# A change to a kernel

A Trainium2 kernel in raw Bass. Each change is traced through the code before it is run; then its result is given, and at the end why.

## The inputs

From the reference program:

~~~python
D_MODEL = 1024
BATCH = 1
SEQ = 1024
DEPTH = 1
N_Q_HEADS = 8
N_KV_HEADS = 2
HEAD_DIM = 64
WINDOW = 128
ATTN_BLOCK = WINDOW
ROPE_THETA = 10000.0
MLSTM_HEADS = 4
MLSTM_HEAD_DIM = 128
MLSTM_CHUNK = 64
CONV_WIDTH = 4
D_FF = -(-8 * D_MODEL // (3 * 256)) * 256
NORM_EPS = 1e-6
ATTN_Q_WIDTH = N_Q_HEADS * HEAD_DIM
ATTN_KV_WIDTH = N_KV_HEADS * HEAD_DIM
MLSTM_WIDTH = MLSTM_HEADS * MLSTM_HEAD_DIM
IN_SPLIT_SIZES = (ATTN_Q_WIDTH, ATTN_KV_WIDTH, ATTN_KV_WIDTH,
                  MLSTM_WIDTH, MLSTM_WIDTH, MLSTM_WIDTH, MLSTM_WIDTH,
                  MLSTM_HEADS, MLSTM_HEADS, D_MODEL, D_MODEL)
IN_WIDTH = sum(IN_SPLIT_SIZES)
RET_HEADS = 8
DSA_HEADS = 8
RET_WIDTH = RET_HEADS * HEAD_DIM
DSA_WIDTH = DSA_HEADS * HEAD_DIM
MIX_WIDTH = RET_WIDTH + DSA_WIDTH
IDX_HEADS = 8
IDX_DIM = 64
TOPK_MAX = 256
RET_CHUNK = 128
Q_BLOCK = 128
D_FF_2 = 2816
CONV_WIDTH_2 = 3
EPS = 1e-6
_drawn_inputs = setup_inputs
def setup_inputs(seed=0):
    out = dict(first_inputs(seed))
    for name, value in second_inputs(seed + 1).items():
        if name != "x":
            out[name + "_2"] = value
    return out
def setup_inputs(seed=0):
    import zlib
    import numpy as np
    out = dict(_drawn_inputs(seed))
    spreads = {}
    factors = {'conv_b': 8.0,
     'attn_sinks': 7.722,
     'mix_norm_post_2': 4.027,
     'ffn_norm_pre_2': 3.753,
     'ffn_norm_post_2': 5.511,
     'conv_b_2': 7.57}
    for name, (base, spread) in spreads.items():
        noise = np.random.default_rng([zlib.crc32(name.encode()), seed]).standard_normal(out[name].shape)
        drawn = base * np.exp(spread * noise) if base else spread * noise
        out[name] = __import__('jax').numpy.asarray(drawn.astype(out[name].dtype))
    for name, factor in factors.items():
        out[name] = (out[name] * factor).astype(out[name].dtype)
    return out
~~~

## The kernel

This version passes the check below. Parts that the changes do not touch are left out, as marked.

~~~python
import itertools
import numpy as np
from contextlib import ExitStack
import concourse.bass as bass
from concourse import mybir
F32 = mybir.dt.float32
R32 = mybir.dt.float32r
I32 = mybir.dt.int32
ALU = mybir.AluOpType
ACT = mybir.ActivationFunctionType
AX = mybir.AxisListType
P = 128
SEQ = 1024
D = 1024
TB = SEQ // P
# ... lines 16 to 19 left out
QH, KVH, HD = 8, 2, 64
MH, MD = 4, 128
# ... lines 22 to 26 left out
RH = 8
# ... lines 28 to 33 left out
        self.eng, self.sem, self.base, self.k, self.i, self.per = eng, sem, 0, 0, None, 0
# ... lines 35 to 45 left out
        at = self.base + self.k
# ... lines 47 to 51 left out
    def sem(self, name):
        self.n += 1
        self.sems.append(self.nc.alloc_semaphore(name=f"{name}_{self.n}"))
        return self.sems[-1]
# ... lines 56 to 59 left out
    def lay(self, kb, name, shape, dt=F32):
        self.n += 1
        return self.nc.alloc_sbuf_tensor_at(f"sb_{name}_{self.n}", shape, dt, offset=self.base + int(kb * 1024))
    def sb(self, scope, name, shape, dt=F32):
        at = self.cursor
# ... lines 65 to 70 left out
    core.cursor = min(core.cursor, at)
# ... lines 72 to 76 left out
class Halves:
# ... lines 78 to 80 left out
    def half(self, k, hf):
# ... lines 82 to 88 left out
def copy(nc, out, x, cst):
    one = cst["ones"][:, 0:1]
    one = one if len(x.shape) == 2 else one.unsqueeze(2)
    return nc.gpsimd.tensor_tensor(out, x, one.to_broadcast(list(x.shape)), ALU.mult)
def in_chunks(eng, round_, chain=None, per=0):
# ... lines 94 to 100 left out
class Opening:
# ... lines 102 to 104 left out
        self.core, self.nc, self.loads, self.rest = core, core.nc, loads, rest
        self.modc, self.cst, self.col, self.hm_gain, self.h, self.ms, self.angles = modc, cst, col, hm_gain, h, ms, angles
        lay = core.lay
# ... lines 108 to 130 left out
        for dst, src in self.loads:
# ... lines 132 to 142 left out
        for dst, src in self.rest:
            sp.dma_start(dst, src).then_inc(self.rest_got, 16)
        sp.wait_ge(self.rest_got, 16 * len(self.rest))
    def tensor(self, pe):
        nc, ps = self.nc, self.core.ps
# ... lines 148 to 154 left out
                    last = nc.tensor.transpose(ps[:, 2 + n % 6, t * P:(t + 1) * P], self.x[hf][:, t, n % KD * P:(n % KD + 1) * P], self.cst["ident"])
                last.then_inc(self.turned, 1)
        def sums(j):
# ... lines 158 to 171 left out
        nc, modc, ps, col = self.nc, self.modc, self.core.ps, self.col
        chain = Chain(dve, self.own)
# ... lines 174 to 207 left out
    def scalar(self, act, split):
# ... lines 209 to 218 left out
        def keep(hf):
            for n in range(hf * KD, hf * KD + KD):
                act.wait_ge(self.turned, n + 1)
                nc.scalar.activation(self.part(n)[0], self.core.ps[:, 2 + n % 6, :], ACT.Copy).then_inc(self.kept, 1)
# ... lines 223 to 233 left out
    def gpsimd(self, pool):
        nc, ms, rs = self.nc, self.ms, self.rs
        pool.wait_ge(self.const_got, 16 * len(self.loads))
        for half in range(2):
            at = slice(4 * half, 4 * half + 4)
            pool.wait_ge(self.squared, 4 * half + 4)
            nc.gpsimd.tensor_scalar(rs[:, at], ms[:, at], EPS, 1.0, ALU.add, ALU.mult).then_inc(self.root, 1)
            pool.wait_ge(self.root, 2 * half + 1)
# ... lines 242 to 248 left out
        for m, n in enumerate(self.POOLED):
            x, part = self.part(n)
            k = n % KD
            pool.wait_ge(self.kept, n + 1)
# ... lines 253 to 259 left out
        self.core, self.wt, self.acc, self.modc, self.cst, self.col = core, wt, acc, modc, cst, col
# ... lines 261 to 297 left out
class Angles:
    def __init__(self, core, scope, cst, pos, cos, sin, zeros):
        self.nc, self.cst, self.pos, self.cos, self.sin, self.zeros = core.nc, cst, pos, cos, sin, zeros
# ... lines 301 to 327 left out
    def sines(self, act):
        act.wait_ge(self.reduced, 1)
        for half in range(2):
            part = slice(half * HD // 2, (half + 1) * HD // 2)
            self.nc.scalar.activation(self.cos[:, :, part], self.rest[:, 0], ACT.Sin).then_inc(self.waves, 1)
            self.nc.scalar.activation(self.sin[:, :, part], self.rest[:, 1], ACT.Sin, scale=(-1.0, 1.0)[half]).then_inc(self.waves, 1)
# ... lines 334 to 514 left out
        self.core, self.nc, self.raw, self.w, self.src, self.h = core, core.nc, raw, w, src, h
# ... lines 516 to 528 left out
class Gates:
    def __init__(self, core, places, if_rows, b_i, b_f, cst, lane, b, gcol, dec, v_ones):
        self.core, self.nc, self.cst, self.if_rows, self.b_i, self.b_f = core, core.nc, cst, if_rows, b_i, b_f
# ... lines 532 to 534 left out
        small = core.lay(places[5], "gate_small", [MH, 3 * TB])
        self.mprev, self.last_less, self.dec_row = (small[:, n * TB:(n + 1) * TB] for n in range(3))
        (self.turned, self.abs_ready, self.exp_out, self.ln_done, self.rows_ready, self.exp_done, self.g_turned) = (core.sem(n) for n in (
# ... lines 538 to 546 left out
    def turn_out(self, pe):
        pe.wait_ge(self.exp_done, 4)
# ... lines 549 to 587 left out
        for q, at in enumerate(LANES):
# ... lines 589 to 597 left out
    def exps(self, act):
        nc, lane = self.nc, self.lane
        act.wait_ge(self.rows_ready, 1)
        nc.scalar.activation(lane[LANES[1]:LANES[1] + MH, :], self.f_row[:, :], ACT.Exp).then_inc(self.exp_done, 1)
        nc.scalar.activation(lane[LANES[2]:LANES[2] + MH, :], self.logf[:, :], ACT.Exp).then_inc(self.exp_done, 1)
        nc.scalar.activation(lane[LANES[3]:LANES[3] + MH, :], self.a_row[:, :], ACT.Exp).then_inc(self.exp_done, 1)
        nc.scalar.activation(self.dec_row, self.dec_row, ACT.Exp).then_inc(self.exp_done, 1)
def window_phase(core, at, h, wv, qT, kT, v, sink, yaT, taps, conv_bias, qkT, soT, gates_of, cst):
    nc, lay = core.nc, core.lay
# ... lines 607 to 612 left out
    pT, ob = lay(at["pT"], "probs_T", [P, 2, 4, P]), lay(at["pT"] + 4, "out_rows", [P, 8, HD])
    masks = lay(at["mask"], "masks", [P, 2, 2 * P])
    small = lay(at["mask"] + 2, "small", [P, 6, 2, 4])
    mx, neg, sd, es, den, part = (small[:, n] for n in range(6))
    gates = gates_of()
    w_got = [core.sem("w_got0"), core.sem("w_got1")]
    (mm_done, base_done, taps_done, silu_done, o_done, hi_done, split_done, s_done, s_read, neg_ready, sunk, exp_done, t_done, t_out_act, t_out_dve,
     pv_done, o_read, ot_done, ya_out, own, passed) = (core.sem(n) for n in (
        "tile_done", "base_done", "taps_done", "silu_done", "o_done", "hi_done", "split_done", "s_done", "s_read", "neg_ready", "sunk", "exp_done",
        "t_done", "t_out_act", "t_out_dve", "pv_done", "o_read", "ot_done", "ya_out", "own", "passed"))
    ps = lambda j: core.ps[:, 2 * j:2 * j + 2, :].rearrange("p b n -> p (b n)")
    column = lambda m: OFF_MQK + m * P if m < n_qk else OFF_MO + (m - n_qk) * P if m < M else OFF_GA
    with nc.Block() as block:
# ... lines 626 to 641 left out
        def _(pe):
# ... lines 643 to 656 left out
            def scores(u):
# ... lines 658 to 665 left out
                last.then_inc(s_done, 1)
            def turn(u):
                pe.wait_ge(exp_done, 5 * u + 5)
# ... lines 669 to 674 left out
                        last = nc.tensor.transpose(core.ps[:, 6 + c, j * P:(j + 1) * P], pr[:, u % 2, j, c * P:(c + 1) * P], cst["ident"])
                last.then_inc(t_done, 1)
            def outputs(u):
                n, g = u // 2, u % 2
                pe.wait_ge(t_out_act, u + 1)
                pe.wait_ge(t_out_dve, u + 1)
# ... lines 681 to 684 left out
                last.then_inc(pv_done, 1)
            def turn_outputs(n):
                pe.wait_ge(o_read, 2 * n + 2)
                for j in range(4):
                    last = nc.tensor.transpose(core.ps[:, 7, j * P:(j + 1) * P], ob[:, 2 * j:2 * j + 2, :], cst["ident"])
                last.then_inc(ot_done, 1)
# ... lines 691 to 714 left out
        def _(dve):
# ... lines 716 to 720 left out
            def maximum(u):
                n, g = u // 2, u % 2
                dve.wait_ge(s_done, u + 1)
                if u >= 2:
                    dve.wait_ge(exp_done, 5 * u - 5)
# ... lines 726 to 731 left out
                nc.vector.tensor_scalar(neg[:, g], mx[:, g], -1.0, None, ALU.mult).then_inc(neg_ready, 1)
                nc.vector.tensor_tensor(sd[:, g], sink[:, g], mx[:, g], ALU.subtract).then_inc(sunk, 1)
            def turned_out(u):
                dve.wait_ge(t_done, u + 1)
                nc.vector.tensor_copy(pT[:, 1], core.ps[:, 7, :]).then_inc(t_out_dve, 1)
                g = u % 2
                dve.wait_ge(exp_done, 5 * u + 5)
                chain(nc.vector.tensor_tensor(den[:, g], den[:, g], es[:, g], ALU.add))
                chain(nc.vector.reciprocal(part[:, g], den[:, g]))
            def scaled(u):
                n, g = u // 2, u % 2
                dve.wait_ge(pv_done, u + 1)
                if n:
                    dve.wait_ge(ot_done, n)
                o = ob[:, 4 * g:4 * g + 4, :].rearrange("p (q a) e -> p a q e", q=2)
                src = core.ps[:, 6, 0:4 * HD].rearrange("p (a q e) -> p a q e", a=2, q=2)
                r = part[:, g].rearrange("p (a q) -> p a q", a=2).unsqueeze(3).to_broadcast([P, 2, 2, HD])
                nc.vector.tensor_tensor(o, src, r, ALU.mult).then_inc(o_read, 1)
# ... lines 750 to 770 left out
        def _(act):
            def exponents(u):
                g = u % 2
                act.wait_ge(neg_ready, u + 1)
                if u >= 2:
                    act.wait_ge(t_done, u - 1)
                    act.wait_ge(o_read, u - 1)
                for j in range(4):
                    nc.scalar.activation(pr[:, g, j], sc[:, g, j], ACT.Exp, bias=neg[:, g, j:j + 1],
                                         accum_out=den[:, g, j:j + 1]).then_inc(exp_done, 1)
                act.wait_ge(sunk, u + 1)
                nc.scalar.activation(es[:, g], sd[:, g], ACT.Exp).then_inc(exp_done, 1)
            def turned_out(u):
                act.wait_ge(t_done, u + 1)
                if u:
                    act.wait_ge(pv_done, u)
                nc.scalar.activation(pT[:, 0], core.ps[:, 6, :], ACT.Copy).then_inc(t_out_act, 1)
            def outputs(n):
                act.wait_ge(ot_done, n + 1)
# ... lines 790 to 826 left out
def recurrent_phase(core, at, h, wv, wba, wbm, qT, kT, v, R, gcol, dec, yaT, soT, w_norm, ya, ym, mT, spill, next_w, cst):
    nc, lay = core.nc, core.lay
# ... lines 829 to 837 left out
    den = lay(at["work"] + 12.125, "den", [P, MH])
    sq, small = lay(at["sq"], "square", [P, MH, MD]), lay(at["sq"] + 2, "head_sums", [P, 2, MH])
# ... lines 840 to 854 left out
    with nc.Block() as block:
# ... lines 856 to 893 left out
        def _(pool):
# ... lines 895 to 907 left out
            def root(n):
                pool.wait_ge(sums, n + 1)
# ... lines 910 to 925 left out
        def _(pe):
# ... lines 927 to 937 left out
            def opening(n):
# ... lines 939 to 950 left out
                last.then_inc(s_done, 1)
# ... lines 952 to 954 left out
                    last = nc.tensor.transpose(core.ps[:, 4, hd * MD:(hd + 1) * MD], kT[:, hd, n * L:(n + 1) * L], cst["ident"])
# ... lines 956 to 982 left out
                    last = nc.tensor.transpose(core.ps[:, 2, hd * MD:(hd + 1) * MD], v[:, n, hd, 0:MD], cst["ident"])
# ... lines 984 to 1013 left out
        def _(dve):
# ... lines 1015 to 1024 left out
            def weighted(n):
                dve.wait_ge(s_done, n + 1)
# ... lines 1027 to 1053 left out
            def centre(n):
                chain(nc.vector.reduce_sum(mean, hrow(n), AX.X))
                chain(nc.vector.tensor_scalar(mean, mean, 1.0 / MD, None, ALU.mult))
                nc.vector.tensor_tensor(hrow(n), hrow(n), mean.unsqueeze(2).to_broadcast([P, MH, MD]), ALU.subtract).then_inc(centred, 1)
            def variance(n):
# ... lines 1059 to 1062 left out
                nc.vector.tensor_scalar(var, var, 1.0 / MD, EPS, ALU.mult, ALU.add).then_inc(sums, 1)
            def normed(n):
                dve.wait_ge(rooted, n + 1)
                dve.wait_ge(centred, n + 1)
                nc.vector.tensor_tensor(hrow(n), hrow(n), var.unsqueeze(2).to_broadcast([P, MH, MD]), ALU.mult).then_inc(rows_ready, 1)
# ... lines 1068 to 1116 left out
        def _(act):
# ... lines 1118 to 1142 left out
            def square(n):
                act.wait_ge(centred, n + 1)
                if n:
                    act.wait_ge(sums, n)
# ... lines 1147 to 1171 left out
class Up:
    CONV, UNITS = 2, 2
    def __init__(self, core, at, h, wg, wu, spill, late, next_w, conv=None):
        self.core, self.nc, self.h, self.sources, self.spill, self.late, self.conv = core, core.nc, h, (wg, wu), spill, late, conv
        base, more_at = at
        lay = core.lay
# ... lines 1178 to 1187 left out
        self.sums = [Pair(lay(base + a, f"h_sum_hi{n}", [P, 4, HALF], R32), lay(base + a + 8, f"h_sum_lo{n}", [P, 4, HALF], R32))
                     for n, a in enumerate((0, 32, 48))]
# ... lines 1190 to 1288 left out
        at = i * 14 + (7 * s + p + 1)
        pool.wait_ge(self.pair_hi, at)
        a, b, op = self.factors(s, p)
        src = a if op is None else self.tmp[:, (5 * s + p) % 2, :].rearrange("p (k c) -> p k c", c=P)
        self.nc.gpsimd.tensor_tensor(self.wp.lo[:, p], src, self.wp.hi[:, p].bitcast(F32), ALU.subtract).then_inc(self.pair_lo, 1)
    def pool(self, pool, closing, following):
# ... lines 1295 to 1302 left out
        nc.gpsimd.tensor_scalar(self.units[:, 0], closing.cst["ident"], 1.0, 0.0, ALU.mult, ALU.add)
        nc.gpsimd.tensor_scalar(self.units[:, 1], closing.cst["ident"], -1.0, 0.0, ALU.mult, ALU.add).then_inc(self.units_made, 1)
# ... lines 1305 to 1337 left out
        nc, core, h = self.nc, self.core, self.h
# ... lines 1339 to 1542 left out
        chain = Chain(dve, self.own)
# ... lines 1544 to 1556 left out
        def old(i, j, before=lambda: None):
# ... lines 1558 to 1651 left out
class Closing:
    BANKS = [0, 1, 2, 3, 4, 5, 6, 7, 0, 1, 2, 3, 6, 7, 1, 3]
    def __init__(self, core, at, tile, kt, wv, gain, mix, x_dram, out_dram, cst, h=None, h_gain=None, h_shift=None, late_banks=(5, 7, 1, 3), first=(), acts=None, before=None):
        self.core, self.nc, self.tile, self.kt, self.wv, self.gain, self.mix = core, core.nc, tile, kt, wv, gain, mix
        self.x_dram, self.out_dram, self.cst, self.h, self.h_gain, self.h_shift = x_dram, out_dram, cst, h, h_gain, h_shift
        lay = core.lay
# ... lines 1658 to 1660 left out
        self.late_banks, self.first, self.acts, self.before = late_banks, first, acts, before
# ... lines 1662 to 1666 left out
        small = lay(at["small"] + 2, "sums", [P, 5 * TB])
# ... lines 1668 to 1720 left out
        src, a, raw, w = self.parts(u)
# ... lines 1722 to 1738 left out
        src, a, raw, w = self.parts(u)
# ... lines 1740 to 1742 left out
        src, a, raw, w = self.parts(u)
# ... lines 1744 to 1786 left out
    def store(self, sp, half):
        for t in range(4 * half, 4 * half + 4):
            sp.wait_ge(self.x_done, t + 1)
            sp.dma_start(self.out_dram[0, t * P:(t + 1) * P, :], self.mix[:, t, :]).then_inc(self.stored[half], 16)
# ... lines 1791 to 1835 left out
    def turn_bank(self, n):
        return 4 + n % 2 if n < KD else self.late_banks[n % len(self.late_banks)]
    def turn(self, pe, n):
        half, ring = (0, 2) if n < KD else (1, len(self.late_banks))
        if n % KD == 0:
            pe.wait_ge(self.y_ready, 4 * half + 4)
# ... lines 1842 to 1873 left out
    def diagonals(self, pool):
        wide = [P, KD, P]
        self.nc.gpsimd.tensor_tensor(self.diag[:, :].rearrange("p (k c) -> p k c", c=P), self.cst["ident"].unsqueeze(1).to_broadcast(wide),
                                     self.gain.unsqueeze(2).to_broadcast(wide), ALU.mult).then_inc(self.diag_ready, 1)
# ... lines 1878 to 1885 left out
                nc.vector.tensor_scalar(self.mix[:, 0, k * P:(k + 1) * P], self.cst["ident"], self.gain[:, k:k + 1], None,
                                        ALU.mult).then_inc(self.diag_ready, 1)
# ... lines 1888 to 1923 left out
    def square(self, act, i):
# ... lines 1925 to 1928 left out
        self.nc.scalar.activation(self.junk[:, 0:HALF], self.core.ps[:, self.BANKS[i], :], ACT.Square, scale=D ** -0.5,
                                  accum_out=self.ssq[:, t, c:c + 1]).then_inc(self.squared, 1)
    def new_square(self, act, t):
        act.wait_ge(self.x_done, t + 1)
        act.wait_ge(self.squared, self.new_square_no(t) - 1)
        self.nc.scalar.activation(self.junk[:, :], self.mix[:, t, :], ACT.Square, scale=D ** -0.5,
                                  accum_out=self.ms[:, t:t + 1]).then_inc(self.squared, 1)
# ... lines 1936 to 1978 left out
    def norm_roots(self, pool, chain, half):
        nc, at = self.nc, slice(4 * half, 4 * half + 4)
        pool.wait_ge(self.squared, self.new_square_no(4 * half + 3))
        chain(nc.gpsimd.tensor_scalar(self.rs2[:, at], self.ms[:, at], EPS, 1.0, ALU.add, ALU.mult))
        nc.gpsimd.tensor_tensor(self.rs2[:, at], self.rs2[:, at], self.cst["minus_half"][:, 0:4], ALU.pow).then_inc(self.rooted, 1)
    def high(self, pool, n):
        pool.wait_ge(self.val_ready, n + 1)
        self.nc.gpsimd.tensor_scalar(self.h.half(n % KD, n // KD).hi, self.value(n), 1.0, 0.0, ALU.mult, ALU.add).then_inc(self.hi_made, 1)
    def pool(self, pool, ahead=None):
        kt = self.kt
        chain = Chain(pool, self.summed)
# ... lines 1990 to 2065 left out
def scores_phase(core, stage, closing, h, wv, base, tables, tables_dram, cos, sin, cst, k_hi, k_lo, av, iw, bias, first_raw, first_w):
    nc, lay = core.nc, core.lay
# ... lines 2068 to 2083 left out
    bank = lambda n: (0, 2, 1)[n % 3]
# ... lines 2085 to 2088 left out
    turn_bank = lambda m: (3, 4, 5)[m % 3] if m < 12 else 3
# ... lines 2090 to 2098 left out
    with nc.Block() as block:
# ... lines 2100 to 2123 left out
        def _(pe):
# ... lines 2125 to 2158 left out
                        last = nc.tensor.transpose(core.ps[:, at, j * P:(j + 1) * P], rs[:, t % 2, j * P:(j + 1) * P], cst["ident"])
# ... lines 2160 to 2162 left out
                        last = nc.tensor.transpose(core.ps[:, at, q * P:(q + 1) * P], q_rows[:, 4 * a + q, :, :].bitcast(F32), cst["ident"])
                last.then_inc(turned, 1)
            def unit(n):
# ... lines 2166 to 2178 left out
                last.then_inc(s_done, 1)
# ... lines 2180 to 2331 left out
        def _(act):
# ... lines 2333 to 2355 left out
            def copies(t):
                n = number[S_, t]
                act.wait_ge(dve_read, n + 1)
                nc.scalar.activation(av[:, t, :], core.ps[:, bank(n), HD:2 * HD], ACT.Copy).then_inc(act_read, 1)
                nc.scalar.activation(iw[:, t, :], core.ps[:, bank(n), 3 * HD:WS], ACT.Copy, scale=TINY).then_inc(act_read, 1)
            def relu(n):
                t, q = units[n]
                act.wait_ge(s_done, n + 1)
# ... lines 2364 to 2439 left out
class TopK:
    def __init__(self, core, scope, bias, tops):
        self.core, self.nc, self.bias, self.tops = core, core.nc, bias, tops
# ... lines 2443 to 2446 left out
        at = core.cursor
# ... lines 2448 to 2471 left out
    def cut_rows(self, act):
        for j in range(NP_):
            act.wait_ge(self.signed, j + 1)
            high = self.rows(j).bitcast(mybir.dt.bfloat16).rearrange("p (n two) -> p n two", two=2)[:, :, 1:2]
            self.nc.scalar.activation(mask_of(self.tops, j).unsqueeze(2), high, ACT.Copy).then_inc(self.cut, 1)
    def compared(self, j, n):
        return mask_of(self.tops, j) if n < TOP_STEPS else self.rows(j)
    def compare(self, dve, chain, n, group):
        nc, at, cols = self.nc, self.value(self.cand), slice(group.start, group.stop)
# ... lines 2481 to 2485 left out
        for j in group:
            if j not in SUMMED:
                chain.note(nc.vector.tensor_scalar(mask_of(self.masks, j), self.compared(j, n), at[:, j:j + 1], 0.0, ALU.is_ge, ALU.add,
                                                   accum_out=self.cnt[:, j:j + 1]))
        if n < BITS - 1:
            chain.note(nc.vector.tensor_scalar(self.later[:, cols], self.cand[:, cols], 1 << (BITS - 2 - n), None, ALU.bitwise_or))
    def count(self, act, n):
        for m, j in enumerate(SUMMED):
# ... lines 2494 to 2496 left out
            self.nc.scalar.activation(mask_of(self.masks, j), mask_of(self.masks, j), ACT.Copy,
                                      accum_out=self.cnt[:, j:j + 1]).then_inc(self.counted, 1)
# ... lines 2499 to 2515 left out
    def sum_above(self, act, j):
        act.wait_ge(self.above, j + 1)
        self.nc.scalar.activation(self.span(self.gt, j), self.span(self.gt, j), ACT.Copy, accum_out=self.cnt[:, j:j + 1]).then_inc(self.summed, 1)
# ... lines 2519 to 2532 left out
class Retention:
    def __init__(self, core, scope, mixT, qT, v_d, k_d, kr, vr, gr, sw, cst):
        self.core, self.nc, self.cst, self.mixT, self.qT = core, core.nc, cst, mixT, qT
# ... lines 2536 to 2555 left out
    def turn_keys(self, pe, r):
        pe.wait_ge(self.kr_got[r % 2], 16 * (r // 2 + 1))
        for j in range(4):
            last = self.nc.tensor.transpose(self.core.ps[:, 3, j * P:(j + 1) * P], self.kr[:, r % 2, j * P:(j + 1) * P], self.cst["ident"])
        return last
    def scores(self, pe, r, turn_out, keys_at):
# ... lines 2562 to 2567 left out
        last.then_inc(self.s_done, 1)
    def outputs(self, pe, r):
        nc, ps, vr = self.nc, self.core.ps, self.heads(self.vr[:, r % 2, :])
# ... lines 2571 to 2586 left out
    def turn_outputs(self, pe, r):
        pe.wait_ge(self.rows_ready, r + 1)
        for j in range(4):
            last = self.nc.tensor.transpose(self.core.ps[:, 3, j * P:(j + 1) * P], self.gr[r % 3][:, j * P:(j + 1) * P], self.cst["ident"])
        return last
    def decays(self, pool, r, turned, keys_at):
# ... lines 2593 to 2595 left out
        nc.gpsimd.tensor_tensor(kr, kr, self.cst["ret_zeta"].unsqueeze(2).to_broadcast([P, RH, HD]), ALU.mult).then_inc(self.kz_done, 1)
# ... lines 2597 to 2600 left out
    def age(self, pool, r):
        pool.wait_ge(self.o_done, r + 1)
        state = self.state[:, :, :, :].rearrange("p j a e -> p j (a e)")
        self.nc.gpsimd.tensor_tensor(state, state, self.cst["ret_chunk"].unsqueeze(2).to_broadcast([P, 4, P]), ALU.mult).then_inc(self.aged, 1)
# ... lines 2605 to 2611 left out
        src = self.core.ps[:, 3, :].rearrange("p (j c) -> p j c", c=P)
        return self.nc.scalar.activation(self.kc[:, :, :], src, ACT.Copy)
    def outputs_out(self, r):
        src = self.core.ps[:, 3, :].rearrange("p (j c) -> p j c", c=P)
# ... lines 2616 to 2624 left out
    def decay(self, dve, r):
        dve.wait_ge(self.s_done, r + 1)
# ... lines 2627 to 2641 left out
    def scaled(self, dve, r):
        gr = self.heads(self.gr[r % 3][:, :])
        dve.wait_ge(self.root, 2 * r + 2)
        dve.wait_ge(self.o_read, r + 1)
        self.nc.vector.tensor_tensor(gr, gr, self.ms[:, r % 2, :].unsqueeze(2).to_broadcast([P, RH, HD]), ALU.mult).then_inc(self.rows_ready, 1)
Q_, K_, V_, G_, A_ = range(5)
STEPS = [max(n - 1, 0) for n in range(4 * TB)] + [BITS] * 11
class Sparse:
    def __init__(self, core, at, small_at, q_tiles, k_parts, av, bias, attT, cst, marked):
# ... lines 2651 to 2675 stand in the diff
            q = self.q_tiles[t][:, u % RH, :]
            nc.tensor.matmul(out, q, self.k_parts.hi[:, at:to], start=True, stop=False)
            last = nc.tensor.matmul(out, q, self.k_parts.lo[:, at:to], start=False, stop=True)
        last.then_inc(self.s_done, 1)
    def turn(self, pe, u):
        t = u // RH
        pe.wait_ge(self.exp_done, u + 1)
        if u:
            pe.wait_ge(self.t_out_act, u if u < 23 or u >= 4 * RH else u - 1)
        if u == 4 * RH:
            pe.wait_ge(self.s_free, u)
        elif u > 4 * RH:
            pe.wait_ge(self.t_out_dve, u - 4 * RH)
# ... lines 2689 to 2717 stand in the diff
        if u % RH == 0 and t >= PICKED[0]:
            dve.wait_ge(self.marked, 2 * (t - PICKED[0] + 1))
        bank = self.score_bank(u)
        src = self.core.ps[:, bank:bank + 2, :].rearrange("p b n -> p (b n)")[:, 0:SPAN[t]] if t >= 4 else self.core.ps[:, bank, 0:SPAN[t]]
        chain(nc.vector.tensor_tensor_reduce(self.sc[:, j, 0:SPAN[t]], src, self.bias[:, AT[t]:AT[t] + SPAN[t]], HD ** -0.5, -3.0e38,
                                             ALU.add, ALU.max, accum_out=self.mx[:, j:j + 1]))
        dve.sem_inc(self.s_free, 1)
        nc.vector.tensor_scalar(self.neg[:, j:j + 1], self.mx[:, j:j + 1], -1.0, None, ALU.mult).then_inc(self.neg_ready, 1)
# ... lines 2726 to 2772 stand in the diff
    items = [(c, t) for c in range(5) for t in range(TB)]
    N = len(items)
    W = 512
    with ExitStack() as scope:
# ... lines 2777 to 2781 left out
        att = sparse_of(top.marked)
        bank = lambda n: n % 3 if n < A_ * TB else n % 2
# ... lines 2784 to 2818 left out
        with nc.Block() as block:
# ... lines 2820 to 2851 left out
            def _(pe):
# ... lines 2853 to 2862 left out
                def turn_rows(n):
                    c, t = items[n]
                    pe.wait_ge(rr_ready, roped[n + 1])
                    for j in range(4):
                        last = nc.tensor.transpose(core.ps[:, 3, j * P:(j + 1) * P], rr[:, rows_no[n] % 2, j * P:(j + 1) * P], cst["ident"])
                    return last
# ... lines 2869 to 2878 left out
                def attending(n, t):
# ... lines 2880 to 2882 left out
                    for k in range(KD):
                        if k == (7 if t == 2 else 5):
                            turn_parts(t - 2)
                        if t == 4 and k == 0:
# ... lines 2887 to 2891 left out
                            att.scores(pe, 0)
                            att.scores(pe, 1)
# ... lines 2894 to 2896 left out
                def unit(u):
# ... lines 2898 to 2904 left out
                    att.head(pe, u)
# ... lines 2906 to 2919 left out
                for n, (c, t) in enumerate(items):
# ... lines 2921 to 2969 left out
                    elif c == Q_ and t == 2:
                        steps(n, 0, 4)
                        turn_rows(0).then_inc(turned, 1)
# ... lines 2973 to 2977 left out
                    if n > 1 and items[n - 1][0] == Q_:
                        turn_free(items[n - 1])
                        turn_rows(n - 1).then_inc(turned, 1)
                for u in range(LATE, TB * RH):
                    unit(u)
                    if u in (16, 20):
# ... lines 2984 to 2993 stand in the diff
                ret.begin(dve, chain)
                top.begin(dve, chain)
                def rope(n):
# ... lines 2997 to 3003 left out
                    co = cos[:, t:t + 1, :].to_broadcast([P, RH, HD])
                    lo = sin[:, t:t + 1, 0:HD // 2].to_broadcast([P, RH, HD // 2])
                    hi = sin[:, t:t + 1, HD // 2:HD].to_broadcast([P, RH, HD // 2])
# ... lines 3007 to 3017 left out
                for n in range(N + 1):
# ... lines 3019 to 3028 left out
                    if n == A_ * TB + 4:
                        att.maximum(dve, chain, 0)
                        att.maximum(dve, chain, 1)
# ... lines 3032 to 3036 left out
                    if 0 <= r < TB:
                        ret.scaled(dve, r)
                    j = n - A_ * TB - 1
                    first, second = EARLY[j + 1] if j + 1 in EARLY else ((), ())
                    for u in first[0:1]:
                        att.rows_of(dve, chain, u)
                    if j in range(NP_):
                        top.add_up(dve, chain, j)
                    for u in first[1:]:
                        att.rows_of(dve, chain, u)
                    if j in range(NP_):
                        top.choose(dve, chain, j)
                    for u in second[0:1]:
                        att.rows_of(dve, chain, u)
                    if j == -1:
                        dve.wait_ge(turned, place[G_, TB - 3] + 1)
                    if j + 1 in range(NP_):
                        top.above_at(dve, chain, j + 1)
                    for u in second[1:]:
# ... lines 3056 to 3062 stand in the diff
                    pool.wait_ge(dve_read, roped[n + 1])
                    a = rr[:, rows_no[n] % 2, :]
                    nc.gpsimd.tensor_tensor(a, a, turned_by[:, :], ALU.add).then_inc(rr_ready, 1)
# ... lines 3066 to 3093 left out
                    if t < TB:
                        pool.wait_ge(q_hi, t + 1)
                        nc.gpsimd.tensor_tensor(q_rows[:, :, 1, :], rr[:, (rows_no[n - 1]) % 2, :].rearrange("p (h e) -> p h e", e=HD),
                                                q_rows[:, :, 0, :].bitcast(F32), ALU.subtract).then_inc(q_lo, 1)
# ... lines 3098 to 3103 stand in the diff
                def highs(c, first, last):
                    for k in range(first, last):
                        n = c * KD + k
                        act.wait_ge(raw_got[n % 4], 16 * (n // 4 + n % 4 // 2))
# ... lines 3108 to 3112 left out
                def rows_out(n):
                    c, t = items[n]
                    turn_done(items[n])
                    nc.scalar.activation(ret.qT[:, t // 4, :, t % 4 * P:(t % 4 + 1) * P], core.ps[:, 3, :].rearrange("p (j q) -> p j q", q=P),
                                         ACT.Copy).then_inc(turn_out, 1)
# ... lines 3118 to 3135 left out
                for n in range(N):
# ... lines 3137 to 3168 left out
                    if 0 < n <= N and items[n - 1][0] == Q_:
                        rows_out(n - 1)
                    first, second = EARLY[n - A_ * TB] if n - A_ * TB in EARLY else ((), ())
                    if n - A_ * TB == 4:
                        att.exponent(act, 0)
                        att.exponent(act, 1)
                    for u in first:
                        att.probs_of(act, u)
                    for u in second[0:1]:
                        att.probs_of(act, u)
# ... lines 3179 to 3185 left out
                    for u in second[1:]:
                        att.probs_of(act, u)
                for u in range(LATE, TB * RH):
                    att.probs_of(act, u)
                    if u == 16:
                        parts_out(TB - 2)
# ... lines 3192 to 3200 stand in the diff
            ("ffn_norm_pre_2", 8), ("ffn_norm_post_2", 8), ("conv_w_2", 132), ("conv_b_2", 44)]
def views(tile, named):
    out, at = {}, 0
    for name, width in named:
# ... lines 3205 to 3207 left out
def block_kernel(nc, dram, out, const_names, ret_names):
# ... lines 3209 to 3212 left out
    H, FREE, X = 7.5, 7.5 + 64, 7.5 + 160
    with ExitStack() as ctx:
        core = Core(nc, dram)
        core.ps = ctx.enter_context(nc.psum_tensor("psum", [P, 8, 512], F32))
        lay = core.lay
# ... lines 3218 to 3228 left out
        cst = {**views(consts, const_names), "ones": ones[:, :]}
# ... lines 3230 to 3237 left out
        early, last = 136, wide_of(const_names) - HD // 2
# ... lines 3239 to 3261 left out
        window_phase(core, dict(raw=FREE + 98, w=w_tiles, y=FREE + 106, sc=FREE + 114, pr=FREE + 122, pT=FREE + 130, mask=FREE + 32.5), h, w_in,
# ... lines 3263 to 3268 left out
        recurrent_phase(core, dict(raw=FREE + 98, w=w_tiles, wb_raw=FREE + 32.5, wb=FREE + 52.5, sg=(FREE + 62, FREE + 134.25), work=FREE + 122, sq=FREE + 52.5),
                        h, w_in, tile_of(dram["w_branch_attn"]), tile_of(dram["w_branch_mlstm"]), qkT[:, 0:4, :], qkT[:, 4:8, :], v_rows, R, gcol, dec,
                        yaT, soT, col("mlstm_norm_w"), lambda k, tok: Pair(yaT_hi[k][:, tok], yaT_lo[:, k, tok]),
                        lambda k, tok: Pair(ymT_hi[:, k, tok], ymT_lo[:, k, tok]), mT,
                        nc.dram_tensor("gates_kept", [2 * KD, P, HALF], F32, kind="Internal").ap(), tile_of(dram["w_out"])[:, 0, :], cst)
# ... lines 3274 to 3277 left out
        closing = Closing(core, dict(raw=H + 32, w=H + 40, gain=H + 56, small=H + 60, a=(FREE + 96, FREE + 104), val=FREE + 4, x=(H, FREE + 64)),
# ... lines 3279 to 3289 left out
        closing = Closing(core, dict(raw=H + 32, w=H + 40, gain=H + 56, small=H + 60, diag=FREE + 12, a=(FREE + 88, FREE + 128), val=FREE + 11, x=(H, None)),
# ... lines 3291 to 3295 left out
        av, iw = lay(FREE + 68.5, "av", [P, TB, HD]), lay(FREE + 70.5, "iw", [P, TB, RH])
# ... lines 3297 to 3310 left out
        attT = lay(FREE + 96, "attended", [P, 4, SEQ])
# ... lines 3312 to 3332 left out
def shape_constants():
# ... lines 3334 to 3336 left out
    small = [("ident", np.eye(128)),
# ... lines 3338 to 3351 left out
    head = 2 * np.arange(4)[None, :] + (p[:, None] >= 64)
# ... lines 3353 to 3380 left out
~~~

## The check

Each version is built for the chip and then run in the instruction-level simulator with its race detector on. The run must end, and the outputs must be finite and agree with the reference within bounds. A version can fail by a data race, a semaphore race, a deadlock, NaN or inf, wrong values, a read of memory that it has not written, or a refusal by the build. The simulator fills memory that was never written with NaN and refuses most reads of bytes that still belong to an earlier tile.

## Change 1, to the kernel above

~~~diff
--- before.py
+++ after.py
@@ -2651,25 +2651,31 @@
         lay = core.lay
         self.core, self.nc, self.q_tiles, self.k_parts, self.av, self.bias, self.attT, self.cst = core, core.nc, q_tiles, k_parts, av, bias, attT, cst
         self.sc, self.pr = lay(at, "scores", [P, 2, SEQ]), lay(at + 8, "probs", [P, 2, SEQ])
-        self.pT, self.ob = lay(at + 16, "probs_T", [P, 2, TB, P]), lay(at + 24, "out_rows", [P, 4, RH, HD])
-        small = lay(small_at, "sparse_small", [P, 4 + 2 * RH])
-        self.mx, self.neg, self.den = small[:, 0:2], small[:, 2:4], small[:, 4:4 + 2 * RH].rearrange("p (a h) -> p a h", h=RH)
+        self.pT = lay(at + 16, "probs_T", [P, 4, TB, P])
+        self.over, self.inverse = lay(at + 36, "inverse_sums", [P, RH, HD]), lay(at + 38, "inverse_turned", [P, 4, P])
+        small = lay(small_at, "sparse_small", [P, 4 + TB * RH])
+        self.mx, self.neg, self.den = small[:, 0:2], small[:, 2:4], small[:, 4:4 + TB * RH].rearrange("p (t h) -> p t h", h=RH)
         self.marked, self.many = marked, TB * RH
-        (self.s_done, self.s_free, self.neg_ready, self.exp_done, self.t_done, self.t_out_act, self.t_out_dve, self.pv_done, self.o_ready, self.ot_done,
-         self.at_out) = (core.sem(n) for n in ("att_scores", "att_free", "neg_ready", "exp_done", "probs_turned", "t_out_act", "t_out_dve", "pv_done",
-                                               "o_ready", "ot_done", "at_out"))
+        (self.s_done, self.s_free, self.neg_ready, self.exp_done, self.t_done, self.t_out_act, self.t_out_dve, self.pv_done, self.o_ready,
+         self.sums_ready, self.wide_ready, self.sums_turned, self.sums_out, self.at_out) = (core.sem(n) for n in (
+            "att_scores", "att_free", "neg_ready", "exp_done", "probs_turned", "t_out_act", "t_out_dve", "pv_done", "o_ready",
+            "sums_ready", "wide_ready", "sums_turned", "sums_out", "at_out"))
     def score_bank(self, u):
         return 4 + u % 2 if u < 4 * RH else 2 * (u % 2)
     def turn_bank(self, u):
         return 4 if u >= 4 * RH else 3 if u > 21 and u % 2 == 0 else 7
-    def out_bank(self, t):
+    def sums_bank(self, t):
         return t % 2 if t < 3 else 7
+    def kept(self, t):
+        return self.pT[:, t, 4:TB, :]
     def scores(self, pe, u):
         nc, t = self.nc, u // RH
         if u >= 2:
             pe.wait_ge(self.s_free, u - 1)
         if u == 4 * RH:
             pe.wait_ge(self.at_out, 3)
+        if u == 4 * RH + 1:
+            pe.wait_ge(self.t_out_act, 4 * RH - 1)
         for at in range(0, SPAN[t], HALF):
             to = min(at + HALF, SPAN[t])
             out = self.core.ps[:, self.score_bank(u) + at // HALF, 0:to - at]
@@ -2689,29 +2695,42 @@
         for b in range(t + 1):
             last = self.nc.tensor.transpose(self.core.ps[:, self.turn_bank(u) + b // 4, b % 4 * P:(b % 4 + 1) * P], self.pr[:, u % 2, b * P:(b + 1) * P], self.cst["ident"])
         last.then_inc(self.t_done, 1)
-    def values(self, pe, u):
-        t, head = u // RH, u % RH
-        pe.wait_ge(self.t_out_act, u + 1)
-        if t >= 4:
-            pe.wait_ge(self.t_out_dve, u - 4 * RH + 1)
-        if head == 0 and t:
-            pe.wait_ge(self.o_ready, t)
-        for b in range(t + 1):
-            last = self.nc.tensor.matmul(self.core.ps[:, 6, head * HD:(head + 1) * HD], self.pT[:, u % 2, b, :], self.av[:, b, :], start=b == 0, stop=b == t)
-        last.then_inc(self.pv_done, 1)
+    def values(self, pe, u, half):
+        t, nc = u // RH, self.nc
+        middle = (t + 2) // 2
+        if half == 0:
+            pe.wait_ge(self.t_out_act, u + 2)
+            if t >= 4:
+                pe.wait_ge(self.t_out_dve, u - 4 * RH + 2)
+            if u % RH == 0 and t:
+                pe.wait_ge(self.o_ready, t)
+        for b in range(0, middle) if half == 0 else range(middle, t + 1):
+            for a in range(2):
+                head = u % RH + a
+                last = nc.tensor.matmul(self.core.ps[a * HD:(a + 1) * HD, 6, head // 2 * P:(head // 2 + 1) * P], self.av[:, b, :],
+                                        self.pT[:, (u + a) % 4, b, :], start=b == 0, stop=b == t)
+                if b == t:
+                    last.then_inc(self.pv_done, 1)
     def head(self, pe, u):
         self.turn(pe, u)
-        if u:
-            self.values(pe, u - 1)
+        if u >= 2:
+            self.values(pe, u - 2 - u % 2, u % 2)
         if u + 2 < self.many:
             self.scores(pe, u + 2)
-    def turn_rows(self, pe, t):
-        pe.wait_ge(self.o_ready, t + 1)
+    def turn_sums(self, pe, t):
+        pe.wait_ge(self.wide_ready, t + 1)
+        if t == 2:
+            pe.wait_ge(self.at_out, 1)
+        if t >= 4:
+            pe.wait_ge(self.sums_out, t - 3)
+        for j in range(4):
+            last = self.nc.tensor.transpose(self.core.ps[:, self.sums_bank(t), j * P:(j + 1) * P], self.over[:, 2 * j:2 * j + 2, :], self.cst["ident"])
+        last.then_inc(self.sums_turned, 1)
+    def widen(self, pool, t):
+        pool.wait_ge(self.sums_ready, t + 1)
         if t:
-            pe.wait_ge(self.at_out, t)
-        for j in range(4):
-            last = self.nc.tensor.transpose(self.core.ps[:, self.out_bank(t), j * P:(j + 1) * P], self.ob[:, t % 4, 2 * j:2 * j + 2, :], self.cst["ident"])
-        last.then_inc(self.ot_done, 1)
+            pool.wait_ge(self.sums_turned, t)
+        copy(self.nc, self.over[:, :, :], self.den[:, t, :].unsqueeze(2).to_broadcast([P, RH, HD]), self.cst).then_inc(self.wide_ready, 1)
     def maximum(self, dve, chain, u):
         nc, t, j = self.nc, u // RH, u % 2
         dve.wait_ge(self.s_done, u + 1)
@@ -2726,47 +2745,58 @@
     def turned_low(self, dve, u):
         t = u // RH
         dve.wait_ge(self.t_done, u + 1)
-        self.nc.vector.tensor_copy(self.pT[:, u % 2, 4:t + 1, :], self.core.ps[:, 5, 0:(t - 3) * P].rearrange("p (b q) -> p b q", q=P)).then_inc(self.t_out_dve, 1)
-    def scaled(self, dve, chain, t):
-        nc, sums = self.nc, self.den[:, t % 2]
+        if u < 4 * RH + 3:
+            dve.wait_ge(self.at_out, 3)
+        self.nc.vector.tensor_copy(self.pT[:, u % 4, 4:t + 1, :], self.core.ps[:, 5, 0:(t - 3) * P].rearrange("p (b q) -> p b q", q=P)).then_inc(self.t_out_dve, 1)
+    def inverted(self, dve, t):
         dve.wait_ge(self.exp_done, (t + 1) * RH)
-        chain(nc.vector.reciprocal(sums, sums))
+        self.nc.vector.reciprocal(self.den[:, t, :], self.den[:, t, :]).then_inc(self.sums_ready, 1)
+    def taken(self, dve, t):
+        src = self.core.ps[:, 6, :].rearrange("p (j q) -> p j q", q=P)
         dve.wait_ge(self.pv_done, (t + 1) * RH)
-        if t >= 4:
-            dve.wait_ge(self.ot_done, t - 3)
-        nc.vector.tensor_tensor(self.ob[:, t % 4, :, :], self.core.ps[:, 6, :].rearrange("p (h e) -> p h e", e=HD),
-                                sums.unsqueeze(2).to_broadcast([P, RH, HD]), ALU.mult).then_inc(self.o_ready, 1)
+        if t < 3:
+            self.nc.vector.tensor_copy(self.kept(t), src).then_inc(self.o_ready, 1)
+        else:
+            dve.wait_ge(self.sums_out, t - 2)
+            self.nc.vector.tensor_tensor(self.attT[:, :, t * P:(t + 1) * P], src, self.inverse[:, :, :], ALU.mult).then_inc(self.o_ready, 1)
+    def scaled(self, dve, t):
+        dve.wait_ge(self.sums_turned, t + 1)
+        dve.wait_ge(self.o_ready, t + 1)
+        src = self.core.ps[:, self.sums_bank(t), :].rearrange("p (j q) -> p j q", q=P)
+        self.nc.vector.tensor_tensor(self.attT[:, :, t * P:(t + 1) * P], self.kept(t), src, ALU.mult).then_inc(self.at_out, 1)
     def rows_of(self, dve, chain, u):
         if u >= 4 * RH:
             self.turned_low(dve, u)
-        if u and u % RH == 0:
-            self.scaled(dve, chain, u // RH - 1)
+        if u % RH == RH - 1:
+            self.inverted(dve, u // RH)
+        if u > RH and u % RH == 1:
+            self.taken(dve, u // RH - 1)
         if u + 2 < self.many:
             self.maximum(dve, chain, u + 2)
     def exponent(self, act, u):
         t, j = u // RH, u % 2
-        if u % RH == 0 and t >= 2:
-            act.wait_ge(self.o_ready, t - 1)
         act.wait_ge(self.neg_ready, u + 1)
         self.nc.scalar.activation(self.pr[:, j, 0:SPAN[t]], self.sc[:, j, 0:SPAN[t]], ACT.Exp, bias=self.neg[:, j:j + 1],
-                                  accum_out=self.den[:, t % 2, u % RH:u % RH + 1]).then_inc(self.exp_done, 1)
+                                  accum_out=self.den[:, t, u % RH:u % RH + 1]).then_inc(self.exp_done, 1)
     def turned_high(self, act, u):
         t = u // RH
         act.wait_ge(self.t_done, u + 1)
         k = min(t + 1, 4)
-        self.nc.scalar.activation(self.pT[:, u % 2, 0:k, :], self.core.ps[:, self.turn_bank(u), 0:k * P].rearrange("p (b q) -> p b q", q=P),
+        self.nc.scalar.activation(self.pT[:, u % 4, 0:k, :], self.core.ps[:, self.turn_bank(u), 0:k * P].rearrange("p (b q) -> p b q", q=P),
                                   ACT.Copy).then_inc(self.t_out_act, 1)
     def probs_of(self, act, u):
         self.turned_high(act, u)
         if u + 2 < self.many:
             self.exponent(act, u + 2)
-    def rows_out(self, act, t):
-        act.wait_ge(self.ot_done, t + 1)
-        self.nc.scalar.activation(self.attT[:, :, t * P:(t + 1) * P], self.core.ps[:, self.out_bank(t), :].rearrange("p (j q) -> p j q", q=P),
-                                  ACT.Copy).then_inc(self.at_out, 1)
+    def turned_sums(self, act, t):
+        act.wait_ge(self.sums_turned, t + 1)
+        if t > 3:
+            act.wait_ge(self.o_ready, t)
+        self.nc.scalar.activation(self.inverse[:, :, :], self.core.ps[:, self.sums_bank(t), :].rearrange("p (j q) -> p j q", q=P),
+                                  ACT.Copy).then_inc(self.sums_out, 1)
 EARLY = {4: ((), (0, 1)), 5: ((2, 3), (4, 5)), 6: ((6, 7), (8, 9)), 7: ((10, 11), (12, 13))}
 LATE = 14
-ROWS_AFTER = {23: 0, 25: 1, 27: 2, 33: 3, 41: 4, 49: 5, 57: 6}
+SUMS_AFTER = {23: 0, 25: 1, 27: 2, 32: 3, 40: 4, 48: 5, 56: 6}
 def spread_phase(core, h, wv, cos, sin, cst, bias, retention_of, spill, q_rows, q_tiles, tops, sparse_of, first_w, next_w, next_raw, next_first):
     nc = core.nc
     starts = [OFF_RET, OFF_RET + 512, OFF_RET + 1024, OFF_RET + 1536, OFF_AQ]
@@ -2984,10 +3014,11 @@
                         turn_parts(TB - 2 + (u == 20))
                     if u == 23:
                         pe.wait_ge(dve_read, roped[N])
-                    if u in ROWS_AFTER:
-                        att.turn_rows(pe, ROWS_AFTER[u])
-                att.values(pe, TB * RH - 1)
-                att.turn_rows(pe, TB - 1)
+                    if u in SUMS_AFTER:
+                        att.turn_sums(pe, SUMS_AFTER[u])
+                for half in range(2):
+                    att.values(pe, TB * RH - 2, half)
+                att.turn_sums(pe, TB - 1)
             @block.vector
             def _(dve):
                 chain = Chain(dve, own)
@@ -3056,7 +3087,9 @@
                         att.rows_of(dve, chain, u)
                 for u in range(LATE, TB * RH):
                     att.rows_of(dve, chain, u)
-                att.scaled(dve, chain, TB - 1)
+                    if SUMS_AFTER.get(u, 3) < 3:
+                        att.scaled(dve, SUMS_AFTER[u])
+                att.taken(dve, TB - 1)
             @block.gpsimd
             def _(pool):
                 def add_turned(n):
@@ -3098,6 +3131,8 @@
                 pool.wait_ge(top.marked, 2 * NP_)
                 pool.wait_ge(next_got, 16)
                 split_tile(nc, pool, passed, next_hi, 1, next_raw, next_first, next_done)
+                for t in range(TB):
+                    att.widen(pool, t)
                 pool.wait_ge(next_done, 1)
             @block.scalar
             def _(act):
@@ -3192,9 +3227,9 @@
                         parts_high(TB - 1)
                     if u == 20:
                         parts_out(TB - 1)
-                    if u in ROWS_AFTER:
-                        att.rows_out(act, ROWS_AFTER[u])
-                att.rows_out(act, TB - 1)
+                    if SUMS_AFTER.get(u, 0) > 2:
+                        att.turned_sums(act, SUMS_AFTER[u])
+                att.turned_sums(act, TB - 1)
 def small_layouts():
     return [("c", 8), ("b_ada", 48), ("g_pre_mix", 8), ("g_post_mix", 8), ("g_pre_ffn", 8), ("g_post_ffn", 8),
             ("mlstm_norm_w", 4), ("conv_w", 32), ("conv_b", 8), ("mix_norm_pre_2", 8), ("mix_norm_post_2", 8),
~~~

### Trace

1. The diff, hunk by hunk.
- Layout: `pT` grows to [P,4,TB,P] at `at+16`. `ob` goes. `over` and `inverse` sit at `at+36` and `at+38`. `den` is per tile. `ot_done` goes and four semaphores arrive.
- Banks and scores: `sums_bank` gives 0, 1, 0, then 7. `kept(t)` is slot t, blocks 4 to 7. `scores` gains a wait at u = 33.
- PE: `values` works on head pairs in two halves with transposed output in bank 6. `turn_sums` transposes `over`. Pool gains `widen`.
- DVE: `turned_low` waits on `at_out`. `inverted`, `taken` and a new `scaled` replace the old `scaled`.
- ACT: `exponent` loses a wait, `turned_high` uses slot u%4, and `turned_sums` replaces `rows_out`.
- Drivers: `SUMS_AFTER`, the tails of four engine programs, and eight `widen` calls.

2. Pair indices. `values(pe, u - 2 - u % 2, u % 2)`: u=2 gives (0,0), u=3 gives (0,1), u=34 gives (32,0), u=63 gives (60,1). The tail gives (62,0) and (62,1). For t=0, `middle` is 1, so half 0 runs b=0 with both start and stop and half 1 is empty without touching `last`. For t=7, `middle` is 4: blocks 0-3, then 4-7. Each pair adds 2 to `pv_done`, so a tile adds 8, matching `(t + 1) * RH`.

3. Can the two open groups of bank 6 clear each other? Head a writes partitions 64a to 64a+63, columns 128*(head//2) onward. The Trainium skill's PSUM page puts the zero region at the bank times the written quadrants: a=0 touches quadrants 0-1 and a=1 touches 2-3. A pair ends before the next pair starts; only turns and scores in other banks stand between its halves. The stationary operand has 64 columns, the moving one 128, and K is 128 on both. Starts at 0 and 64 are legal. No group is cleared.

4. Does a new `pT` write overtake its reader? `turned_high(4)` writes slot 0, read by values(0,0) at head 2. It waits for `t_done` 5, from turn(4), issued after it. Slot 1 at u=5 has the same reader. Slot 2 at u=6 was read at head 4, before turn(6). The tensor engine page says MATMULs complete in program order, so `t_done` proves those reads. `turned_low` uses the same signal.

5. Kept tiles. `taken(0)` runs at u=9, writing slot 0 blocks 4-7; tiles 1 and 2 follow at 17 and 25. Up to u=31 `turned_high` writes at most blocks 0-3. At u=32,33,34 `turned_low` wants blocks from 4 in slots 0,1,2 and waits for `at_out` 3. That count comes from `scaled(2)`, issued by DVE after `rows_of(27)`, so it can be met. u=35 uses slot 3, never kept.

6. Bank 6 reuse. values(8,0) at head 10 waits for `o_ready` 1 from `taken(0)` in rows_of(9), which waits for `pv_done` 8 from values(6,1) at head 9. Is that a new cycle in the early schedule? rows_of(9) also calls maximum(11), whose scores(11) was already issued in head(9), so DVE needed head 9 before. Head 10 needs only u=9 of DVE. No loop forms.

7. Sums banks. t=0 goes to bank 0 after head 23 and the `dve_read` wait; t=1 to bank 1; t=2 to bank 0 after `at_out` 1. scores(32), issued in head 30, waits for `at_out` 3 before banks 0 and 1. scores(33) enters banks 2 and 3. The last even turn in bank 3 is u=30, and `t_out_act` 31 covers its ACT read. t=3 goes to bank 7 after head 32, whose turn waited for `t_out_act` 32, so turned_high(31) has left the bank. Later tiles wait for `sums_out` t-3, exactly the previous tile's ACT read.

8. Sums and `over`. `inverted(t)` at u=8t+7 waits for `exp_done` 8(t+1). With a den row per tile, the removed `o_ready` wait in `exponent` guarded nothing that remains. `widen(t)` waits for `sums_ready` t+1 and `sums_turned` t, so it follows the previous PE read. Its operands are SBUF: `ones` is broadcast through three dimensions and den is [P,8,1] broadcast to [P,8,64]. GPSIMD touches no PSUM.

9. Is `inverse` single-buffered safely? turned_sums(3) gives `sums_out` 1; `taken(3)` at u=33 wants 1 and gives `o_ready` 4. turned_sums(4) after u=40 wants `o_ready` 4, and `taken(4)` at 41 wants `sums_out` 2. At the end turn_sums(7) wants `sums_out` 4 and `wide_ready` 8, turned_sums(7) wants `o_ready` 7 from u=57, and `taken(7)` wants `sums_out` 5 and `pv_done` 64. All are reached.

10. Could PE starve on Pool? turn_sums(0) after head 23 needs widen(0), which stands behind `top.marked`, `next_got` and `split_tile`. Top-k runs in the n loop, before the `LATE` loop. What issues the `next_got` DMA is left out, so no cycle can be shown there.

11. Values. Transposing `over[:, 2j:2j+2, :]` places head 2j+a at partitions 64a+e, the same rows as bank 6, with queries in columns. The product is the old `attT` layout, and the reciprocal scales each query and head once. Bank 6 is read only by DVE, bank 7 sums only by ACT, and DVE takes one PSUM input in both products.

12. Space. `pT` fills `at+16` to `at+32`, the old outer edge, but slots 2 and 3 are now written from u=2 and u=3, whereas `ob` was first written at tile 0's end. `over` and `inverse` occupy `at+36` to `at+40`, and den adds 192 bytes per partition. The `at` values and neighbours are left out. No overlap is shown; the skipped 4 KiB fits with a neighbour being avoided.

13. Weighing. Counts, banks, written bits and layout close in the printed lines. The riskiest new access is the write of kept or later blocks in `pT`, closed by `dve.wait_ge(self.at_out, 3)`; bank 3 is closed by the added `t_out_act` wait. What remains is early use of the enlarged region and Pool's late position, both resting on left-out lines. The forecast is a pass, with a placement race as the main alternative.

Verdict before the run: it passes the check (chance of passing: 71 in 100).

### Result

The version passed the check. It also gave the right result on a Trainium2 chip.

## Why change 1 passed

A near version failed with a data race:

~~~text
PsumBankConflict: PSUM bank conflict (core 0): PE WRITE(psum) and the earlier Activation READ(psum) both use PSUM bank 3, partitions 0-31, and nothing orders them: the earlier instruction is Activation instruction #1285 and engine PE is only synchronized with Activation instructions through #1284.
Prior Instruction I-18897 : ACT Activation wait:S[probs_turned_546]>=31 out=[dt.float32@sb_probs_T_538_13563_set+2048:[[4096, 128], [1, 512]]] in=[dt.float32@psum_set+1536:[[4096, 128], [1, 512]], 0, 1, 0] func=ActivationFunctionType.Copy  update:S[t_out_act_547]++1
[cut]
~~~

From that version to this one:

~~~diff
--- before.py
+++ after.py
@@ -2675,4 +2675,6 @@
         if u == 4 * RH:
             pe.wait_ge(self.at_out, 3)
+        if u == 4 * RH + 1:
+            pe.wait_ge(self.t_out_act, 4 * RH - 1)
         for at in range(0, SPAN[t], HALF):
             to = min(at + HALF, SPAN[t])
~~~

The tight place is PSUM bank 3 when scores move to banks 0 to 3. `turn_bank(30)` is 3, and `turned_high(30)` copies that bank to slot 2 of `pT` and raises `t_out_act` to 31. `scores(33)`, issued in `head(31)`, starts at `score_bank(33)` = 2 and also fills bank 3.

Before the change, `head(31)` ran `values(30)` first, and its `pe.wait_ge(self.t_out_act, u + 1)` waited for 31. Now `head(31)` runs `values(28, 1)`. Half 1 has no wait, and half 0 in `head(30)` waited only for 30. `turn(31)` asks for `u - 1` = 30 as well. The protection thus left with the pairing, and `pe.wait_ge(self.t_out_act, 4 * RH - 1)` at u = 33 puts 31 back.

The near version lacks only that wait. Its message names the Activation read that waits for `probs_turned` 31, so u = 30, in bank 3, with PE synchronized through #1284 and the reader being #1285. The part shown prints no PE instruction; the writer is `scores(33)`, the first PE write to bank 3 after `turn(30)` and the one that the added wait holds back. The rule that two engines' accesses to one bank and quadrant need an order comes from the message and from the Trainium skill's PSUM page, which reports an error and wrong data on silicon. The near version's behaviour on a chip: not run.

The trace in hindsight. The forecast was right. Step 7 decided it: `turn(30)` uses bank 3 and `t_out_act` 31 covers its Activation read. It did not say that the old `values(30)` had supplied this wait.

Step 3 is false in "only turns and scores in other banks stand between its halves". `turn_sums(3)` follows head 32, between `values(30, 0)` and `values(30, 1)`, and `turn_parts` follows unit 16, between the halves of pair 14. `turn_sums(3)` writes bank 7, so bank 6 stays untouched by it.

Step 6 is false in "`pv_done` 8 from values(6,1) at head 9". For tile 0 half 1 is empty, as step 2 says, so `pv_done` reaches 8 through `values(6, 0)` at head 8; the conclusion that no loop forms stands.

Steps 10 and 12 rested on left-out lines. The passing run settles that Pool's late `widen` calls did not deadlock, and that the earlier writes to `pT` and the new `over` and `inverse` raised no reported overlap.

To carry over. When a consumer is delayed to work in pairs, list the semaphore waits that its old position gave to later writes on the same engine, and recount them where the bank assignment switches, as at u = 33 here.
